# A change to a kernel

A Trainium2 kernel in raw Bass. Each change is traced through the code before it is run; then its result is given, and at the end why.

## The inputs

From the reference program:

~~~python
D_MODEL = 1024
BATCH = 1
SEQ = 512
DEPTH = 2
GRID_W = 64
CHUNK = 128
Q_BLOCK = 128
D_A = D_MODEL // 2
H_A = 8
HD_A = D_A // H_A
D_B = D_MODEL // 2
HEAD_DIM = 64
H_B = D_B // HEAD_DIM
KV_HEADS = 2
Q_PER_KV = H_B // KV_HEADS
D_KV = KV_HEADS * HEAD_DIM
ROPE_AXIS_DIM = HEAD_DIM // 2
ROPE_THETA = 10000.0
EPS = 1e-6
SPLITS = (D_A, D_A, D_A, D_B, D_KV, D_KV, D_B)
D_IN = sum(SPLITS)
D_MIX = D_A + D_B
DEPTH_2 = 1
N_META = 16
BLOCK = 128
PAD = BLOCK - N_META
SB_HEADS = 8
SB_WIDTH = SB_HEADS * HEAD_DIM
SWA_Q_HEADS = 16
SWA_KV_HEADS = 2
SWA_GROUP = SWA_Q_HEADS // SWA_KV_HEADS
SWA_WIDTH = SWA_Q_HEADS * HEAD_DIM
SWA_KV_WIDTH = SWA_KV_HEADS * HEAD_DIM
WINDOW = 128
RMS_EPS = 1e-6
SPLITS_2 = (SB_WIDTH, SB_WIDTH, SB_WIDTH, SWA_WIDTH, SWA_KV_WIDTH, SWA_KV_WIDTH, SB_WIDTH, SWA_WIDTH, D_MODEL, D_MODEL)
IN_COLS = sum(SPLITS_2)
_drawn_inputs = setup_inputs
def setup_inputs(seed=0):
    out = dict(first_inputs(seed))
    for name, value in second_inputs(seed + 1).items():
        if name != "x":
            out[name + "_2"] = value
    return out
def setup_inputs(seed=0):
    import zlib
    import numpy as np
    out = dict(_drawn_inputs(seed))
    spreads = {}
    factors = {'ln_a_b': 3.499,
     'q_norm_g': 8.0,
     'k_norm_g': 8.0,
     'meta_tokens_2': 4.277,
     'norm_gain_2': 8.0,
     'attn_sinks_2': 8.0,
     'final_norm_gain_2': 2.711}
    for name, (base, spread) in spreads.items():
        noise = np.random.default_rng([zlib.crc32(name.encode()), seed]).standard_normal(out[name].shape)
        drawn = base * np.exp(spread * noise) if base else spread * noise
        out[name] = __import__('jax').numpy.asarray(drawn.astype(out[name].dtype))
    for name, factor in factors.items():
        out[name] = (out[name] * factor).astype(out[name].dtype)
    return out
~~~

## The kernel

This version passes the check below. Parts that the changes do not touch are left out, as marked.

~~~python
import numpy as np
import concourse.bass as bass
from concourse import mybir
from contextlib import ExitStack
F32 = mybir.dt.float32
F32R = mybir.dt.float32r
ALU = mybir.AluOpType
ACT = mybir.ActivationFunctionType
AX = mybir.AxisListType
I32 = mybir.dt.int32
P = 128
SEQ, D = 512, 1024
NT, KT = SEQ // P, D // P
# ... lines 14 to 26 left out
UNITS_BY_SLAB = [6, 8, 12, 16, 20, 22, 24, 26, 28, 30, 31, 32, 36, 40, 47, 48]
UNITS = 48
CREDIT = 5
FIRST_UNITS = [(0, 0), (0, 1), (1, 0), (1, 1), (0, 2), (0, 3), (1, 2), (1, 3)]
TILE_UNITS = [3, 4, 7, 8]
TILE_AT = {3: 2, 4: 3}
LAST_UNITS = [(2, 0), (2, 1), (3, 0), (3, 1), (2, 2), (3, 2), (2, 3), (3, 3)]
OUT_UNITS = [3, 4, 6, 8]
RING = 2
DIN2 = 6400
META = 16
SB_Q, SB_K, SB_V, SW_Q, SW_K, SB_Z, SW_Z, G_SB, G_SW = 0, 512, 1024, 1536, 2560, 2816, 3328, 4352, 5376
# ... lines 39 to 45 stand in the diff
SLABS2 += [("w_branch_sb_2", 0, 4), ("w_branch_swa_2", 0, 8)]
for i in range(1, 4):
    SLABS2 += [("w_in_2", G_SB + 256 * i, 8)] * (i > 1)
# ... lines 49 to 58 stand in the diff
UNITS_BY_SLAB2 = [7, 10, 13, 15, 17, 21, 22, 24, 29, 33, 37, 41, 45] + [47 + 2 * i for i in range(20)] + \
                 [89, 93, 100, 101]
DVE_SLABS = [21, 24, 28, 32]
TURNS_AT = [(), (0,), (1, 2), (3, 4), (5, 6), (7, 8), (9,), ()]
GATE_STEPS = [2, 5, 8, 10, 13, 16, 18, 21, 24, 26, 29, 32, 34, 36, 40]
GATE_ENDS = [2, 5, 8, 11, 14]
GATE_SLAB_HI, GATE_SLAB_LOW = [3, 4, 6, 7], [4, 5, 7, 8]
BRANCH_HI, BRANCH_LOW = [9, 10], [12, 13]
Z_AT = [0, 512, 1024, 896]
Z_WIDTH = [512, 384, 256, 128]
Z_ALL = 1280
def insert_dim(ap, pos, n, step=0):
# ... lines 71 to 75 left out
def build(nc, a, out):
    with ExitStack() as ctx:
# ... lines 78 to 102 left out
        whi = [sb(f"whi{i}", [P, KT, 256], F32R) for i in range(RING)]
        wlo = [sb(f"wlo{i}", [P, KT, 256], F32R) for i in range(RING)]
        hhi = sb("hhi", [P, KT, SEQ], F32R)
        hlo = sb("hlo", [P, KT, SEQ], F32R)
# ... lines 107 to 216 left out
            return ps[:, b:b + 3, :].rearrange("p b n -> p (b n)")[:, 0:Z_ALL]
        def piece_of(ap, piece):
            a0, a1 = PIECES[piece]
            return ap[:, a0:a1]
        def key_tile(ap, j):
            return ap[..., Z_AT[j]:Z_AT[j] + Z_WIDTH[j]]
        def meta_keys(ap, h):
            return ap[:, 112 - META * h:240 - META * h]
        def stacked_values(t, part):
            v = vsb[:, t]
            return bass.AP(v.tensor, v.offset + 64 * part, [list(v.ap[0]), [2 * P, 4], [HD if part else 3 * HD, 2], [1, HD]])
# ... lines 228 to 234 stand in the diff
        def turn_bank(n):
            return ps[:, T_BANK + (n + n // 8 + 1) % 2, :]
        def inverse_bank(c):
            return ps[:, T_BANK + (9 * c + 9) % 2, :]
        def pair_sums(ap, c):
            return ap[:, 8 * (c % 2):8 * (c % 2) + 8]
        def wide(ap):
            return ap.rearrange("p (k a) n -> p k (a n)", a=2)
        def vn_buffer(t):
            return (t1[:], t2[:], sq[:, 0, :], sq[:, 1, :])[t]
        tri, tri_rest, ident_r = (consts_r[:, 128 * i:128 * i + 128] for i in range(3))
# ... lines 246 to 259 left out
        ps = ctx.enter_context(nc.psum_tensor("ps", [P, 8, SEQ], F32))
# ... lines 261 to 272 left out
        slab_split = sem("slab_split")
        unit_done = sem("unit_done")
# ... lines 275 to 319 left out
        z_tanh, gate_done = sem("z_tanh"), sem("gate_done")
        qk_hi, qk_lo = sem("qk_hi"), sem("qk_lo")
# ... lines 322 to 324 left out
        sp_hi, sp_lo = sem("sp_hi"), sem("sp_lo")
        z_summed = sem("z_summed")
        w_exp = sem("w_exp")
# ... lines 328 to 331 left out
        km_masked, kt_done, km_hi, km_lo = sem("km_masked"), sem("kt_done"), sem("km_hi"), sem("km_lo")
# ... lines 333 to 358 left out
        def _(sp):
# ... lines 360 to 417 left out
            def slab2(j):
                name, col, n = SLABS2[j]
                src = a[name][0].rearrange("(k p) n -> p k n", p=P)
                dst = raw[j % RING][:, 0:n, :]
                if j in HALF_K2:
                    at_, k0 = col // 512 * 512, 4 * (col // 256 % 2)
                    src, dst = src[:, k0:k0 + 4, at_:at_ + 512], wide(raw[j % RING])
# ... lines 425 to 446 left out
            for j in range(2, len(SLABS2)):
# ... lines 448 to 455 left out
        def _(pool):
# ... lines 457 to 507 left out
            def split2_lo(j):
                s, n = j % RING, SLABS2[j][2]
                pool.wait_ge(whi_done, DEPTH * SLABS + j + 1)
                pool.tensor_tensor(wlo[s][:, 0:n, :], raw[s][:, 0:n, :], whi[s][:, 0:n, :].bitcast(F32),
                                   ALU.subtract).then_inc(slab_split, 1)
            pool.wait_ge(meta_sq, 1)
            m = small2[0:META, 0:1]
            pool.tensor_tensor(m, m, eps_tile[0:META, 0:1], ALU.add).then_inc(meta_step, 1)
            pool.wait_ge(meta_step, 1)
            pool.tensor_tensor(small2[0:META, 1:2], m, minus_half[0:META, 0:1], ALU.pow).then_inc(meta_root, 1)
            pool.wait_ge(slab_split, DEPTH * SLABS + 2 * RING)
            def split2_hi(j, h):
                s, n = j % RING, SLABS2[j][2]
                pool.wait_ge(sp_lo, 2 * h + 4)
                pool.wait_ge(whi_done, DEPTH * SLABS + j)
                pool.wait_ge(w_loaded[s], 16 * (DEPTH * SLABS // RING + j // RING + 1))
                pool.wait_ge(unit_done, DEPTH * UNITS + CREDIT + UNITS_BY_SLAB2[j - 2])
# ... lines 525 to 530 stand in the diff
            pool.wait_ge(sp_lo, 16)
            pool.wait_ge(slab_split, DEPTH * SLABS + RING + 9)
            split2_lo(9)
            pool.wait_ge(sbo_done, 8)
            pool.memset(vwm[:].bitcast(F32), 0.0).then_inc(vw_clear, 1)
            for j in range(10, 18):
                if j in (13, 14):
                    continue
                if j == 15:
                    pool.wait_ge(slab_split, DEPTH * SLABS + RING + j)
                split2_lo(j)
            def window_gated(w):
# ... lines 543 to 546 left out
            def window_out_lo(w):
                n, u = w // 4, w % 4
                q = slice(n * P, n * P + P)
# ... lines 550 to 552 left out
            def part_low(j, n, parts, hi_part):
                s, k = j % RING, slice(2 * n, 2 * n + 2)
                pool.wait_ge(hi_part, n + 1)
                ins = pool.tensor_tensor(wlo[s][:, k, :], raw[s][:, k, :], whi[s][:, k, :].bitcast(F32), ALU.subtract)
# ... lines 557 to 578 left out
            for j in range(22, len(SLABS2)):
# ... lines 580 to 595 left out
        def _(act):
            act.dma_start(x[:, 0, 512:], a["x"][0, 0:P, 512:]).then_inc(x_loaded[0], 16)
            act.dma_start(norm_gain[:], rows_to_all(a["norm_gains"], 0, D)).then_inc(norm_loaded, 16)
            def split_hi(l, i):
# ... lines 600 to 604 left out
                act.wait_ge(unit_done, l * UNITS + before + CREDIT)
                if n == len(IN_SLABS):
                    act.activation(whi[s][:, 0:4, :], raw[s][:, 0:4, :], ACT.Copy).then_inc(mix_slab_hi, 1)
                    act.activation(whi[s][:, 4:8, :], raw[s][:, 4:8, :], ACT.Copy).then_inc(whi_done, 1)
                    return
                act.activation(whi[s][:, :, 0:w], raw[s][:, :, 0:w], ACT.Copy).then_inc(whi_done, 1)
            def first_slab_hi(l, i, piece):
                if piece == 0:
                    act.wait_ge(first_loaded, l * 16 + 16 * (i // SLABS) + 16)
                    act.wait_ge(unit_done, l * UNITS + UNITS_BY_SLAB[SLABS - RING] + UNITS * (i // SLABS - 1) + CREDIT)
                else:
                    act.wait_ge(w_loaded[0], l * (8 * SLABS) + 16 * (i // RING) + 16)
                k = slice(4 * piece, 4 * piece + 4)
                act.activation(whi[0][:, k, :], raw[0][:, k, :], ACT.Copy).then_inc(whi_done if piece else first_hi, 1)
            def transposed_x(l, ahead, t):
                for half in range(2):
                    act.wait_ge(tr_done, l * 47 + ahead * 47 + 2 * t + half + 1)
                    act.activation(hhi[:, 4 * half:4 * half + 4, t * P:t * P + P],
# ... lines 623 to 648 left out
            with act.Fori(0, DEPTH) as l:
                transposed_x(l, 0, 3)
                def q_copy(t):
                    act.wait_ge(unit_done, l * UNITS + CREDIT + TILE_UNITS[t])
# ... lines 653 to 662 left out
                for t in range(0, NT, 2):
                    act.wait_ge(unit_done, l * UNITS + CREDIT + 8 + t + 2)
# ... lines 665 to 700 left out
                for c in range(4):
                    act.wait_ge(unit_done, l * UNITS + CREDIT + 20 + c + 1)
# ... lines 703 to 728 left out
                def tanh_ga(h):
                    c = h - 4
                    act.wait_ge(unit_done, l * UNITS + CREDIT + 28 + c + 1)
# ... lines 732 to 734 left out
                def copy_low_part(h):
                    d, other = (slice(64 * e, 64 * e + 64) for e in (h % 2, 1 - h % 2))
# ... lines 737 to 778 left out
                def sum_out(j, t):
                    act.wait_ge(unit_done, l * UNITS + CREDIT + (36 + t + 1 if j == 0 else 40 + OUT_UNITS[t]))
# ... lines 781 to 808 left out
            def split2(j):
                s, n = j % RING, SLABS2[j][2]
                act.wait_ge(w_loaded[s], 16 * (DEPTH * SLABS // RING + j // RING + 1))
                act.wait_ge(unit_done, base + (UNITS_BY_SLAB2[j - 2] if j >= 2 else (UNITS_BY_SLAB[14] - UNITS, 0)[j]))
                act.activation(whi[s][:, 0:n, :], raw[s][:, 0:n, :], ACT.Copy).then_inc(whi_done, 1)
            def unit(n):
                act.wait_ge(unit_done, base + n)
# ... lines 816 to 823 left out
            split2(2)
# ... lines 825 to 827 left out
            split2(3)
# ... lines 829 to 835 left out
            def qk_parts(i):
                c, f = i // 2, QK_BANK[i]
                unit(QK_UNIT[i])
                if c >= 2:
                    act.wait_ge(z_made, 2 * (c - 1))
                for e in range(2):
                    r = slice(64 * e, 64 * e + 64)
                    if i % 2 == 0:
                        for half in range(2):
                            last = copy(qsb[64 * half:64 * half + 64, 2 * (c % 2) + e, 0, :], ps[r, f, :], HD ** -0.5)
                    else:
                        last = copy(ksb[r, 2 * (c % 2) + e, :], ps[r, f, :])
                    last.then_inc(qk_hi, 1)
            def meta_keys_hi(n):
                act.wait_ge(kt_done, n + 1)
                for e in range(2):
                    r = slice(64 * e, 64 * e + 64)
                    last = copy(kmp[r, 4 * n + e:4 * n + 4:2, :], meta_key_columns(n)[r])
                last.then_inc(km_hi, 1)
            qk_parts(1)
            qk_parts(3)
            split2(4)
            qk_parts(0)
            meta_keys_hi(0)
            qk_parts(2)
            split2(5)
# ... lines 862 to 869 left out
            def terms_hi(h):
                if h:
                    act.wait_ge(terms_read, h)
                for n in range(2):
                    act.wait_ge(sp_done, 2 * h + n + 1)
                    copy(piece_of(spr[:, 0, :], n), piece_of(sp_[:, h % 2, :], n)).then_inc(sp_hi, 1)
            def copy_low_part(h):
                d, other = (slice(64 * e, 64 * e + 64) for e in (h % 2, 1 - h % 2))
                act.wait_ge(sbo_done, h + 1)
                copy(ymain[d, h // 2, :], ps[other, stick_bank(h, 2), :]).then_inc(sbo_copied, 1)
            stick_terms(0, 1)
            stick_terms(0, 0)
# ... lines 882 to 888 stand in the diff
                act.wait_ge(z_summed, h + 1)
                act.wait_ge(sp_lo, 2 * h + 2)
                act.activation(sp_[:, h % 2, :], scores(h), ACT.Exp).then_inc(w_exp, 1)
                if h == 0:
# ... lines 893 to 905 stand in the diff
            copy(zraw[:], zm).then_inc(zraw_copied, 1)
            link(act.activation(spm[:], zm, ACT.Abs))
            link(act.activation(spm[:], spm[:], ACT.Exp, scale=-1.0))
            act.activation(spm[:], spm[:], ACT.Ln, bias=1.0).then_inc(ln_meta, 1)
            act.wait_ge(sp_meta, 1)
            copy(sprm[:, 0, :], spm[:]).then_inc(sprm_hi, 1)
            act.wait_ge(sbo_done, 8)
            for i in range(2):
                unit(24 + 2 * i + 2)
                copy(tokw[:, 2 * i:2 * i + 2, 1024:1280],
                     ps[:, i, :].rearrange("p (t n) -> p t n", t=2)).then_inc(tokw_copied, 1)
# ... lines 917 to 922 left out
            split2(10)
# ... lines 924 to 928 left out
            for half in range(2):
                split2(11 + 2 * half)
# ... lines 931 to 933 left out
                split2(12 + 2 * half)
            def tokens_transposed_hi(p):
# ... lines 936 to 941 left out
                else:
                    cols = slice(META, META + SEQ) if i == 8 else slice(0, META)
# ... lines 944 to 948 left out
            for c in range(8):
                unit(45 + c + 1)
                if c >= 2:
                    act.wait_ge(gate_done, 4 + c - 1)
# ... lines 953 to 955 left out
                if c % 2 == 1 and c < 7:
                    split2(15 + c // 2)
# ... lines 958 to 979 left out
            split2(18)
# ... lines 981 to 984 left out
            def part_hi(j, n, parts, hi_part):
                s, k = j % RING, slice(2 * n, 2 * n + 2)
                if n == 0:
                    act.wait_ge(w_loaded[s], 16 * (DEPTH * SLABS // RING + j // RING + 1))
                    act.wait_ge(unit_done, base + UNITS_BY_SLAB2[j - 2])
                ins = act.activation(whi[s][:, k, :], raw[s][:, k, :], ACT.Copy)
# ... lines 991 to 994 left out
            def other_half(w):
# ... lines 996 to 998 left out
                for e in range(2):
                    r, o = slice(64 * e, 64 * e + 64), slice(64 - 64 * e, 128 - 64 * e)
# ... lines 1001 to 1006 left out
            for w in range(17):
                if w:
                    transposed_hi(w - 1)
                if w == 15:
                    split2(21)
# ... lines 1012 to 1027 left out
            split2(22)
            split2(23)
            for g in range(1, 4):
                j = 17 + 4 * g
                for k in range(2) if g > 1 else (1,):
# ... lines 1033 to 1037 left out
                    split2(j + 2 + k)
                split2(j + 4)
                split2(j + 5)
            split2(35)
            split2(36)
# ... lines 1043 to 1058 left out
        def _(dve):
# ... lines 1060 to 1067 left out
            def first_slab_low(l, i, piece):
# ... lines 1069 to 1073 left out
                k = slice(4 * piece, 4 * piece + 4)
                dve.tensor_tensor(wlo[0][:, k, :], raw[0][:, k, :], whi[0][:, k, :].bitcast(F32),
                                  ALU.subtract).then_inc(slab_split if piece else first_low, 1)
            def transposed_x(l, ahead, t, halves=(0, 1)):
                for half in halves:
                    dve.wait_ge(h_hi, l * 8 + ahead * 8 + 2 * t + half + 1)
                    k, n = slice(4 * half, 4 * half + 4), slice(t * P, t * P + P)
                    dve.tensor_tensor(hlo[:, k, n], ps[:, 2 * t + half, :].rearrange("p (k n) -> p k n", k=4),
                                      hhi[:, k, n].bitcast(F32), ALU.subtract).then_inc(h_ready, 1)
            def slab_low(l, i):
# ... lines 1084 to 1087 left out
                dve.tensor_tensor(wlo[s][:, :, 0:w], raw[s][:, :, 0:w], whi[s][:, :, 0:w].bitcast(F32),
# ... lines 1089 to 1102 left out
            with dve.Fori(0, DEPTH) as l:
# ... lines 1104 to 1115 left out
                for i in range(2):
                    gain = insert_dim(qk_gain[:, i, :], 1, NT)
                    dve.tensor_tensor(rope_g[:, i, 0], rope[:, 0], gain, ALU.mult)
                    for half in range(2):
                        o, sn = by_half(rope_g[:, i, 1])[:, :, :, half, :], by_half(rope[:, 1])[:, :, :, half, :]
                        last = dve.tensor_tensor(o, sn, by_half(gain)[:, :, :, 1 - half, :], ALU.mult)
# ... lines 1122 to 1153 left out
                def transposed_low(j):
# ... lines 1155 to 1160 left out
                    else:
                        dve.wait_ge(thi_done, l * 46 + 14)
                        for g in range(2):
                            for half in range(2):
                                last = dve.tensor_tensor(kll[64 * half:64 * half + 64, g, :], b[64 * g:64 * g + 64],
# ... lines 1166 to 1190 left out
                for t in range(NT):
                    dve.wait_ge(unit_done, l * UNITS + CREDIT + 16 + t + 1)
# ... lines 1193 to 1196 left out
                for lo, hi in ((v_hi_lo[:, :, :, 64:128], v_hi_lo[:, :, :, 0:64]),
                               (v_lo_hi[:, :, :, 0:64], v_lo_hi[:, :, :, 64:128])):
                    last = dve.tensor_tensor(lo, tok[:, :, 640:768].rearrange("p t (g d) -> p t g d", g=2),
# ... lines 1200 to 1215 left out
                def read_head(h):
                    d = slice(64 * (h % 2), 64 * (h % 2) + 64)
# ... lines 1218 to 1239 left out
                def gated_mix(h):
                    c = h % 4
                    if h < 4:
                        dve.wait_ge(unit_done, l * UNITS + CREDIT + 24 + h + 1)
# ... lines 1244 to 1271 left out
                def mix_slab_low_of(piece):
# ... lines 1273 to 1277 left out
                    k = slice(4 * piece, 4 * piece + 4)
                    dve.tensor_tensor(wlo[0][:, k, :], raw[0][:, k, :], whi[0][:, k, :].bitcast(F32), ALU.subtract)\
# ... lines 1280 to 1391 left out
            dve.wait_ge(unit_done, base + 10)
# ... lines 1393 to 1396 left out
            def stick_gate(c):
                dve.wait_ge(z_tanh, c + 1)
                dve.scalar_tensor_tensor(gate_sb[:, c, :], gate_sb[:, c, :], 2.0, ps[:, GATE_BANK[c], :], ALU.mult,
                                         ALU.mult).then_inc(gate_done, 1)
            def qk_parts(i):
                c, f = i // 2, QK_BANK[i]
                for e in range(2):
                    dve.wait_ge(qk_hi, 2 * QK_PLACE[i] + e + 1)
                    slot = 2 * (c % 2) + e
                    r, o = slice(64 * e, 64 * e + 64), slice(64 - 64 * e, 128 - 64 * e)
                    if i % 2 == 0:
                        for half in range(2):
                            last = low(qsb[64 * half:64 * half + 64, slot, 1, :], ps[r, f, :], qsb[r, slot, 0, :],
                                       HD ** -0.5)
                    else:
                        last = low(ksb[o, slot, :], ps[r, f, :], ksb[r, slot, :])
                last.then_inc(qk_lo, 1)
            def meta_keys_masked(n):
                dve.wait_ge(unit_done, base + (13, 19)[n])
                masked(yb2[:, 256 * n:256 * n + 256], meta_key_tokens(n), 4 * n, 4).then_inc(km_masked, 1)
            def meta_keys_lo(n):
                dve.wait_ge(km_hi, n + 1)
                for e in range(2):
                    r, o = slice(64 * e, 64 * e + 64), slice(64 - 64 * e, 128 - 64 * e)
                    mine = slice(4 * n + e, 4 * n + 4, 2)
                    last = low(kmp[o, mine, :], meta_key_columns(n)[r], kmp[r, mine, :])
                last.then_inc(km_lo, 1)
            def slab2_low(j):
                dve.wait_ge(whi_done, DEPTH * SLABS + j + 1)
                dve.wait_ge(slab_split, DEPTH * SLABS + RING + j)
                low(wlo[j % RING][:], raw[j % RING][:], whi[j % RING][:]).then_inc(slab_split, 1)
            qk_parts(1)
            qk_parts(3)
            meta_keys_masked(0)
            qk_parts(0)
            meta_keys_lo(0)
            qk_parts(2)
            def sb_read(h):
                d = slice(64 * (h % 2), 64 * (h % 2) + 64)
# ... lines 1436 to 1461 left out
            slab2_low(6)
            for h in range(8):
                v = sp_[:, h % 2, :]
                if 1 <= h < 7:
                    stick_softplus(h + 1, 1)
                dve.wait_ge(w_exp, h + 1)
                link(dve.tensor_copy(wr[:, 0, :], v))
                low(wr[:, 1, :], v, wr[:, 0, :]).then_inc(w_lo, 1)
                if h == 0:
                    stick_softplus(1, 1)
                if h == 1:
                    meta_keys_masked(1)
                if h < 7:
# ... lines 1475 to 1486 stand in the diff
                    dve.scalar_tensor_tensor(spm[:], zm, 0.0, spm[:], ALU.max, ALU.add).then_inc(sp_meta, 1)
# ... lines 1488 to 1495 stand in the diff
                    dve.wait_ge(sprm_lo, 1)
                    dve.tensor_tensor(spm[:], ps[:, SUM_BANK, :], zraw[:], ALU.add).then_inc(meta_z, 1)
            dve.wait_ge(meta_exp, 1)
            split(wrm[:, 0, :], wrm[:, 1, :], spm[:]).then_inc(wrm_lo, 1)
            def stick_out(c):
                dve.wait_ge(metao_done, c + 1)
                dve.wait_ge(gate_done, c + 1)
                dve.wait_ge(sbo_read, 8)
                link(dve.tensor_tensor(yb2[:], ps[:, 4 + c, :], ymain[:, c, :], ALU.add))
                link(dve.scalar_tensor_tensor(yb2[:], yb2[:], 0.5, gate_sb[:, c, :], ALU.mult, ALU.mult))
                split(ysb[:, 0, c, :], ysb[:, 1, c, :], yb2[:]).then_inc(ysb_ready, 1)
                dve.wait_ge(ysb_ready, c + 1)
            dve.wait_ge(vw_hi, 1)
            for g in range(2):
                d = slice(1152 + 64 * g, 1216 + 64 * g)
# ... lines 1511 to 1527 left out
            for half in range(2):
                for t in range(NT):
                    dve.wait_ge(tokw_copied, 3 + 4 * half + t + 1)
                    rotate(tokw[:, t, 512 * half:512 * half + 512], rope[:, 0, t, :], rope[:, 1, t, :], P, None)
                    if (half, t) == (0, 3):
                        slab2_low(13)
# ... lines 1534 to 1537 left out
            slab2_low(14)
            def tokens_transposed_lo(p):
# ... lines 1540 to 1545 left out
                else:
                    cols = slice(META, META + SEQ) if i == 8 else slice(0, META)
# ... lines 1548 to 1553 left out
            for c in range(8):
                dve.wait_ge(z_tanh, 4 + c + 1)
                dve.scalar_tensor_tensor(gate_sw[:, c, :], tgz(c), 1.0, ps[:, 6 + c % 2, :], ALU.add, ALU.mult)\
                   .then_inc(gate_done, 1)
# ... lines 1558 to 1563 left out
            def window_out(w):
# ... lines 1565 to 1567 left out
                for e in range(2):
                    r = slice(64 * e, 64 * e + 64)
                    o = ps[r, 6, :].rearrange("p (c e n) -> p c e n", c=2, e=2)[:, :, e, :]
                    last = dve.tensor_tensor(yw[r, w % 2], o, other_part[r, w % 2], ALU.add)
# ... lines 1572 to 1597 left out
            for w in range(18):
                if w < 16:
                    window_norm(w)
                if w == 0:
                    slab2_low(18)
# ... lines 1603 to 1606 left out
                if w == 15:
                    slab2_low(21)
# ... lines 1609 to 1611 left out
            for g in range(4):
                if g:
                    slab2_low(DVE_SLABS[g])
                for c in (2 * g, 2 * g + 1):
                    dve.wait_ge(g_tanh, 4 * g + 2 + c % 2 + 1)
                    for k in range(2):
                        dve.wait_ge(unit_done, base + 53 + 8 * g + (4 if g else 6) + 2 * k + c % 2 + 1)
# ... lines 1619 to 1624 left out
            slab2_low(36)
# ... lines 1626 to 1634 left out
            for t in range(3):
                dve.wait_ge(unit_done, base + 93 + OUT_UNITS[t])
# ... lines 1637 to 1642 left out
            dve.wait_ge(unit_done, base + 93 + OUT_UNITS[3])
# ... lines 1644 to 1648 left out
        def _(pe):
            def product(out_ap, lhi, llo, rhi, rlo, n, first=True, last=True):
                for k in range(n):
                    pe.matmul(out_ap, lhsT=lhi(k), rhs=rhi(k), start=first and k == 0, stop=False, skip_group_check=True)
                    pe.matmul(out_ap, lhsT=lhi(k), rhs=rlo(k), start=False, stop=False, skip_group_check=True)
                    m = pe.matmul(out_ap, lhsT=llo(k), rhs=rhi(k), start=False, stop=last and k == n - 1,
                                  skip_group_check=True)
                return m
# ... lines 1657 to 1664 left out
            pe.sem_inc(unit_done, CREDIT)
# ... lines 1666 to 1674 left out
            with pe.Fori(0, DEPTH) as l:
                def slab_here(i):
                    pe.wait_ge(slab_split, l * SLABS + RING + i + 1)
                def by_token(i, t, out_ap):
                    s, w = i % RING, IN_SLABS[i][1]
                    product(out_ap, lambda k: hhi[:, k, t * P:t * P + P], lambda k: hlo[:, k, t * P:t * P + P],
                            lambda k: whi[s][:, k, 0:w], lambda k: wlo[s][:, k, 0:w], KT).then_inc(unit_done, 1)
                def by_token_half(i, half, t):
                    s = i % RING
                    hi, lo = wide(whi[s]), wide(wlo[s])
                    m = None
                    for at_ in (0, 2):
                        if (i, t) == (0, 0):
                            pe.wait_ge(*((slab_split, l * SLABS + RING + 1) if at_ else (first_low, l + 1)))
                        m = product(ps[:, t, :], lambda k: hhi[:, 4 * half + at_ + k, t * P:t * P + P],
                                    lambda k: hlo[:, 4 * half + at_ + k, t * P:t * P + P], lambda k: hi[:, at_ + k, :],
                                    lambda k: lo[:, at_ + k, :], 2, first=half == 0 and at_ == 0,
                                    last=half == 1 and at_ == 2)
                    m.then_inc(unit_done, 1)
                def by_column(i, col, bank, part=None):
                    s = i % RING
                    ks = range(KT) if part is None else range(4 * part, 4 * part + 4)
                    for k in ks:
                        wh, wl = whi[s][:, k, col:col + P], wlo[s][:, k, col:col + P]
                        pe.matmul(ps[:, bank, :], lhsT=wh, rhs=hhi[:, k, :], start=k == 0, stop=False)
                        pe.matmul(ps[:, bank, :], lhsT=wh, rhs=hlo[:, k, :], start=False, stop=False)
                        m = pe.matmul(ps[:, bank, :], lhsT=wl, rhs=hhi[:, k, :], start=False, stop=k == KT - 1)
                    if part != 0:
                        m.then_inc(unit_done, 1)
# ... lines 1704 to 1752 left out
                for i in range(8):
# ... lines 1754 to 1761 left out
                    for j in range(2):
                        t = 2 * half + j
                        o = ps[:, F_BANK + i % 2, 256 * j:256 * j + 256]
                        m = product(o, lambda k: vn[:, 0, t, c * P:c * P + P], lambda k: vn[:, 1, t, c * P:c * P + P],
# ... lines 1766 to 1822 left out
                for i, t, piece in halves_of_two + [(i, t, None) for i, t in whole]:
# ... lines 1824 to 1838 left out
                    tt = slice(t * P, t * P + P)
                    o = ps[:, 2 * t + i // 2, :]
                    hi, lo = wide(whi[i % RING]), wide(wlo[i % RING])
                    for n in range(4) if piece is None else (2 * piece, 2 * piece + 1):
# ... lines 1843 to 1845 left out
                        m = product(o, lambda _: yh[:, tt], lambda _: yl[:, tt], lambda _: hi[:, n, :],
                                    lambda _: lo[:, n, :], 1, first=i % 2 == 0 and n == 0, last=i % 2 == 1 and n == 3)
                    if piece != 0:
                        m.then_inc(unit_done, 1)
            def slab2_here(j):
                pe.wait_ge(slab_split, DEPTH * SLABS + RING + j + 1)
            def tokens(j, t, out_ap):
                s, tt = j % RING, slice(t * P, t * P + P)
                product(out_ap, lambda k: hhi[:, k, tt], lambda k: hlo[:, k, tt],
                        lambda k: whi[s][:, k, :], lambda k: wlo[s][:, k, :], KT).then_inc(unit_done, 1)
            def tokens_half(j, half, t):
                s, tt = j % RING, slice(t * P, t * P + P)
                hi, lo = wide(whi[s]), wide(wlo[s])
                m = None
                for at_ in (0, 2):
                    if (j, t) == (0, 0):
                        pe.wait_ge(*((slab_split, DEPTH * SLABS + RING + 1) if at_ else (first_low, DEPTH + 1)))
                    m = product(ps[:, t, :], lambda k: hhi[:, 4 * half + at_ + k, tt],
                                lambda k: hlo[:, 4 * half + at_ + k, tt], lambda k: hi[:, at_ + k, :],
                                lambda k: lo[:, at_ + k, :], 2, first=half == 0 and at_ == 0, last=half == 1 and at_ == 2)
                m.then_inc(unit_done, 1)
            def meta_values(j):
                hi, lo = wide(whi[j % RING]), wide(wlo[j % RING])
                rows = lambda part, k: hm[:, part, 4 * j + k, :, :].rearrange("p a n -> p (a n)")
                product(ps[:, 6, :], lambda k: rows(0, k), lambda k: rows(1, k), lambda k: hi[:, k, :],
                        lambda k: lo[:, k, :], 4, first=j == 0, last=j == 1).then_inc(unit_done, 1)
            def meta_tokens(j, out_ap, copies=8):
                s = j % RING
                rows = lambda part, k: hm[:, part, k, 0:copies, :].rearrange("p a n -> p (a n)")
                product(out_ap, lambda k: rows(0, k), lambda k: rows(1, k),
                        lambda k: whi[s][:, k, :], lambda k: wlo[s][:, k, :], KT).then_inc(unit_done, 1)
            def columns(j, half, out_ap, rhi=None, rlo=None):
# ... lines 1878 to 1883 stand in the diff
                if (j, t) == (1, 0):
                    slab2_here(j)
                pe.wait_ge(h_ready, 8 * DEPTH + 2 * t + 1 + j)
                if (j, t) == (0, 3):
                    pe.wait_ge(start_done, 1)
                    for k in range(KT):
                        m = pe.matmul(ps[:, 6, META * k:META * k + META], lhsT=meta_row[:, k * P:k * P + P],
                                      rhs=ident[0:META, 0:META], is_transpose=True)
                    m.then_inc(mt_done, 1)
                tokens_half(j, j, t)
                if t == 3:
                    if j == 0:
                        pe.wait_ge(hm_ready, 1)
                    meta_values(j)
            def qk_unit(i):
                c = i // 2
                slab2_here(QK_SLAB[i])
# ... lines 1901 to 1907 stand in the diff
                for c in range(2):
                    m = pe.matmul(meta_key_columns(n)[:, c, :], lhsT=yb2[:, 256 * n + P * c:256 * n + P * c + P],
                                  rhs=ident[:], is_transpose=True)
                m.then_inc(kt_done, 1)
            def gate_unit(c):
                slab2_here(4 + 3 * (c // 2))
                pe.wait_ge(*[(qk_lo, 3), (qk_lo, 3), (w_exp, 5), (w_exp, 6)][c])
                columns(4 + 3 * (c // 2), c % 2, ps[:, GATE_BANK[c], :]).then_inc(unit_done, 1)
            def z_cols(h, j, frm):
                at_ = Z_AT[j] % SEQ
                return ps[:, stick_bank(h, Z_AT[j] // SEQ), at_ + P * (frm - j):at_ + Z_WIDTH[j]]
            def stick_slot(h):
                return 2 * ((h // 2) % 2) + h % 2
            def stick_meta_scores(h):
                pe.wait_ge(qk_lo, (3, 4, 4, 4, 6, 6, 8, 8)[h])
# ... lines 1923 to 1936 stand in the diff
                    pe.wait_ge(gate_done, h - 3)
                if j == 2 and h >= 2:
                    pe.wait_ge(sbo_read, h - 1)
                slot = stick_slot(h)
                k, q = ksb[:, slot, P * j:P * j + P], qsb[:, slot, :, P * j:]
                pe.matmul(z_cols(h, j, j), lhsT=k, rhs=q[:, 0], start=j < 3, stop=False, skip_group_check=True)
                if (h, j) == (0, 0):
                    pe.wait_ge(consts_ready, 1)
                pe.matmul(z_cols(h, j, j)[:, 0:P], lhsT=ident_r, rhs=mask_sb, start=False, stop=False,
# ... lines 1946 to 1952 stand in the diff
                tile_scores(h, 3)
                tile_scores(h, 2).then_inc(z_made, 1)
            def stick_sums(h):
                def add(to, j, part, last=False):
                    return pe.matmul(z_cols(h, to, j), lhsT=tri if to == j else tri_rest,
                                     rhs=key_tile(spr[:, part, :], j), start=False, stop=last, skip_group_check=True)
                pe.wait_ge(sp_lo, 2 * h + 1)
                for part in range(2):
                    for j in (3, 2, 1):
                        add(j, j, part, part == 1)
                        add(j - 1, j, part)
# ... lines 1964 to 1966 left out
                for part in range(2):
                    m = pe.matmul(ps[:, SUM_BANK, :], lhsT=meta_keys(ones_meta, h), rhs=key_tile(spr[:, part, :], 0),
# ... lines 1969 to 1971 left out
                pe.wait_ge(w_lo, h + 1)
                for j in range(NT):
                    for part in range(2):
                        m = pe.matmul(ps[:, stick_bank(h, 2), P * j:], lhsT=vsb[:, j, h, :],
                                      rhs=wr[:, part, Z_AT[j]:Z_AT[j] + Z_WIDTH[j]], start=j == 0 and part == 0,
                                      stop=j == NT - 1 and part == 1, skip_group_check=True)
                m.then_inc(sbo_done, 1)
            qk_unit(1)
            qk_unit(3)
            pe.wait_ge(sv_lo, 4)
            meta_tokens(2, meta_key_tokens(0))
# ... lines 1983 to 1990 stand in the diff
                if 1 <= h < 7:
                    first_scores(h + 1)
# ... lines 1993 to 2005 stand in the diff
                    if h == 6:
                        slab2_here(8)
                        pe.wait_ge(w_exp, 7)
                    for t in (2 * h - 12, 2 * h - 11):
                        tokens(8, t, ps[:, t // 2, 256 * (t % 2):256 * (t % 2) + 256])
# ... lines 2011 to 2018 stand in the diff
                m = pe.matmul(ps[:, SUM_BANK, :], lhsT=tri_meta, rhs=sprm[:, part, :], start=False, stop=part == 1,
                              skip_group_check=True)
            m.then_inc(meta_summed, 1)
            def stick_meta_values():
                pe.wait_ge(wrm_lo, 1)
                for c in range(4):
                    product(ps[:, 4 + c, :], lambda k: vsm[:, 0, c, :], lambda k: vsm[:, 1, c, :],
                            lambda k: wrm[:, 0, :], lambda k: wrm[:, 1, :], 1).then_inc(metao_done, 1)
            for j in range(9, 13):
                slab2_here(j)
                for t in range(NT):
# ... lines 2030 to 2050 left out
            for c in range(8):
                if c % 2 == 0:
                    slab2_here(13 + c // 2)
                if c < 2:
                    pe.wait_ge(ysb_ready, 4)
                else:
                    pe.wait_ge(gate_done, 4 + c - 1)
                columns(13 + c // 2, c % 2, ps[:, 6 + c % 2, :]).then_inc(unit_done, 1)
# ... lines 2059 to 2103 left out
            def merge_gate(i, k):
                s, cc = (17 + i // 2) % RING, slice(P * (i % 2), P * (i % 2) + P)
                if k == 0:
                    slab2_here(17 + i // 2)
                    if i:
                        pe.wait_ge(g_tanh, i)
                m = product(ps[:, 7, :], lambda _: whi[s][:, k, cc], lambda _: wlo[s][:, k, cc],
                            lambda _: hhi[:, k, :], lambda _: hlo[:, k, :], 1, first=k == 0, last=k == KT - 1)
                if k == KT - 1:
                    m.then_inc(unit_done, 1)
            window_scores(0)
            window_scores(1)
            pe.wait_ge(gate_done, 12)
# ... lines 2117 to 2120 left out
            for w in range(17):
# ... lines 2122 to 2126 left out
                elif w >= 15:
                    slab2_here(20)
                    pe.wait_ge(ysb_ready, 4)
                    pe.wait_ge(sw_exp, 14 + w)
                    stick_branch(20, w - 15).then_inc(unit_done, 1)
# ... lines 2132 to 2138 left out
            slab2_here(21)
            pe.wait_ge(sw_exp, 32)
            for part in range(2):
                for e in range(2):
                    cc = slice(P * e, P * e + P)
                    for k in range(4 * part, 4 * part + 4):
                        if e == 0 and k in (0, 4, 6):
                            pe.wait_ge(ysw_ready, {0: 14, 4: 15, 6: 16}[k])
                        m = product(ps[:, 2 + e, :], lambda _: whi[21 % RING][:, k, cc], lambda _: wlo[21 % RING][:, k, cc],
                                    lambda _: qw[:, 2 * k, :], lambda _: qw[:, 2 * k + 1, :], 1, first=k == 0,
                                    last=k == KT - 1)
                    if part:
                        m.then_inc(unit_done, 1)
            for g in range(1, 4):
                for k in range(1 if g == 1 else 0, 4):
                    j = 17 + 4 * g + k
                    slab2_here(j)
                    for e in range(2):
# ... lines 2157 to 2171 left out
                        m.then_inc(unit_done, 1)
            for i, t in [(i, t) for i in range(2) for t in range(NT)] + LAST_UNITS:
                if t == 0:
                    slab2_here(33 + i)
                tt = slice(t * P, t * P + P)
                o = ps[:, 2 * t + i // 2, :]
                hi, lo = wide(whi[(33 + i) % RING]), wide(wlo[(33 + i) % RING])
                if (i, t) == (0, 0):
                    pe.wait_ge(merged, 7)
                for n in range(4):
# ... lines 2182 to 2184 left out
                    m = product(o, lambda _: mg[:, 0, c, tt], lambda _: mg[:, 1, c, tt], lambda _: hi[:, n, :],
                                lambda _: lo[:, n, :], 1, first=c == 0, last=c == KT - 1)
                m.then_inc(unit_done, 1)
# ... lines 2188 to 2213 left out
def kernel(**inputs):
    import concourse.bacc as bacc
    from concourse.bass_utils import run_bass_kernel_spmd
    def lay(nc):
        arrays, aps = {}, {}
        data = {n: inputs[n] for n in ["x", "w_in", "w_out", "post_g", "ln_a_g", "ln_a_b", "spatial_w",
                                       "spatial_b", "q_norm_g", "k_norm_g", "w_in_2", "w_branch_sb_2",
# ... lines 2221 to 2240 left out
~~~

## The check

Each version is built for the chip and then run in the instruction-level simulator with its race detector on. The run must end, and the outputs must be finite and agree with the reference within bounds. A version can fail by a data race, a semaphore race, a deadlock, NaN or inf, wrong values, a read of memory that it has not written, or a refusal by the build. The simulator fills memory that was never written with NaN and refuses most reads of bytes that still belong to an earlier tile. The race detector takes semaphore waits and drains, with what follows from them, as order. Queue order serves between TensorE's matmuls and transposes, except in the row-tile case below; on another engine it does not order a compute instruction's write after an earlier compute instruction's read, whatever the distance. It also counts as data races, when nothing orders them, two engines on one PSUM bank and 32-partition quadrant, reads included; two matmuls from different row tiles of one tiling mode into one bank and quadrant; and two Pool instructions in which different Q7 cores both read or both write the same 16 partitions, the cores being counted from each operand's start partition. A wait on an engine's compute instruction covers its earlier compute instructions. Most reads of SBUF or PSUM bytes last written under another tensor's name are refused, padding included.

## Change 1, to the kernel above

~~~diff
--- before.py
+++ after.py
@@ -39,7 +39,7 @@
 HALF_K2 = (0, 1, 9, 10, 11, 12, 33, 34, 35, 36)
 SLABS2 = [("w_in_2", SB_V, 8), ("w_in_2", SB_V + 256, 8)]
 SLABS2 += [("w_in_2", SB_K, 8), ("w_in_2", SB_Q, 8), ("w_in_2", SB_Z, 8)]
-SLABS2 += [("w_in_2", SB_Q + 256, 8), ("w_in_2", SB_K + 256, 8), ("w_in_2", SB_Z + 256, 8)]
+SLABS2 += [("w_in_2", SB_K + 256, 8), ("w_in_2", SB_Q + 256, 8), ("w_in_2", SB_Z + 256, 8)]
 SLABS2 += [("w_in_2", SW_K, 8)]
 SLABS2 += [("w_in_2", SW_Q + 256 * i, 8) for i in range(4)] + [("w_in_2", SW_Z + 256 * i, 8) for i in range(4)]
 SLABS2 += [("w_in_2", G_SB, 8), ("w_in_2", G_SW, 8), ("w_in_2", G_SB + 256, 8)]
@@ -49,10 +49,11 @@
     SLABS2 += [("w_in_2", G_SW + 256 * i, 8), ("w_branch_sb_2", 256 * i, 4), ("w_branch_swa_2", 256 * i, 8)]
 SLABS2 += [("w_out_2", 256 * i, 8) for i in range(4)]
 QK_FIRST = [1, 3, 0, 2]
-QK_UNIT = [14, 11, 15, 12, 18, 20, 21, 22]
-QK_PLACE = [2, 0, 3, 1, 4, 5, 6, 7]
-QK_SLAB = [3, 2, 3, 2, 5, 6, 5, 6]
-QK_BANK = [4, 5, 6, 7, 1, 5, 1, 5]
+QK_LATER = [5, 4, 7, 6]
+QK_UNIT = [14, 11, 15, 12, 20, 18, 22, 21]
+QK_PLACE = [2, 0, 3, 1, 5, 4, 7, 6]
+QK_SLAB = [3, 2, 3, 2, 6, 5, 6, 5]
+QK_BANK = [4, 5, 6, 7, 5, 1, 5, 1]
 GATE_UNIT = [16, 17, 23, 24]
 GATE_BANK = [4, 5, 1, 5]
 SUM_BANK, META_BANK = 3, 7
@@ -228,7 +229,7 @@
         def by_pairs(ap):
             return ap.rearrange("p (c e d) -> p c e d", c=4, e=2)
         def meta_key_tokens(n):
-            return ps[:, (SUM_BANK, 4)[n], 0:256]
+            return ps[:, SUM_BANK, 0:256] if n == 0 else ps[:, 6, 256:512]
         def meta_key_columns(n):
             b = ps[:, (SUM_BANK, 4)[n], 256:512]
             return b.rearrange("p (c n) -> p c n", c=2)
@@ -525,6 +526,7 @@
                 pool.tensor_copy(whi[s][:, 0:n, :], raw[s][:, 0:n, :]).then_inc(whi_done, 1)
             for j in range(2, 6):
                 split2_lo(j)
+            split2_hi(6, -1)
             split2_hi(7, 2)
             split2_hi(8, 3)
             split2_hi(9, 5)
@@ -882,7 +884,6 @@
             terms_hi(0)
             gate_terms(0)
             gate_terms(1)
-            split2(6)
             for h in range(8):
                 if 1 <= h < 7:
                     stick_terms(h + 1, 1)
@@ -893,13 +894,13 @@
                     stick_terms(1, 1)
                 if h < 7:
                     stick_terms(h + 1, 0)
+                    if h == 1:
+                        meta_keys_hi(1)
                     terms_hi(h + 1)
                     if h < 4:
-                        qk_parts(4 + h)
+                        qk_parts(QK_LATER[h])
                     if h in (4, 5):
                         gate_terms(h - 2)
-                    if h == 1:
-                        meta_keys_hi(1)
                     copy_low_part(h)
             zm = ps[:, META_BANK, :]
             act.wait_ge(z_made, 8)
@@ -1475,12 +1476,12 @@
                     stick_softplus(h + 1, 0)
                     stick_totals(h + 1)
                     terms_lo(h + 1)
+                    if h == 1:
+                        meta_keys_lo(1)
                     if h < 4:
-                        qk_parts(4 + h)
+                        qk_parts(QK_LATER[h])
                     if h in (4, 5):
                         stick_gate(h - 2)
-                    if h == 1:
-                        meta_keys_lo(1)
                 else:
                     zm = ps[:, META_BANK, :]
                     dve.wait_ge(ln_meta, 1)
@@ -1488,8 +1489,8 @@
                     dve.wait_ge(sprm_hi, 1)
                     low(sprm[:, 1, :], spm[:], sprm[:, 0, :]).then_inc(sprm_lo, 1)
                 sb_read(h)
-                if h in (3, 4):
-                    slab2_low(4 + h)
+                if h in (2, 4):
+                    slab2_low(6 + h // 2)
                 if h == 7:
                     dve.wait_ge(meta_summed, 1)
                     dve.wait_ge(zraw_copied, 1)
@@ -1878,6 +1879,11 @@
                 s, cc = j % RING, slice(P * half, P * half + P)
                 return product(out_ap, lambda k: whi[s][:, k, cc], lambda k: wlo[s][:, k, cc],
                                rhi or (lambda k: hhi[:, k, :]), rlo or (lambda k: hlo[:, k, :]), SLABS2[j][2])
+            def half_columns(j, half, k_half, out_ap):
+                s, cc, k0 = j % RING, slice(P * half, P * half + P), 4 * k_half
+                return product(out_ap, lambda k: whi[s][:, k0 + k, cc], lambda k: wlo[s][:, k0 + k, cc],
+                               lambda k: hhi[:, k0 + k, :], lambda k: hlo[:, k0 + k, :], 4, first=k_half == 0,
+                               last=k_half == 1)
             for n, (j, t) in enumerate(FIRST_UNITS):
                 if n in TILE_AT:
                     x_transposed(DEPTH, 0, TILE_AT[n])
@@ -1901,7 +1907,12 @@
                 if i == 2:
                     pe.wait_ge(sv_lo, 5)
                 elif i >= 4:
-                    pe.wait_ge(w_exp, i - 3)
+                    pe.wait_ge(w_exp, QK_PLACE[i] - 3)
+                if i == QK_LATER[1]:
+                    half_columns(QK_SLAB[i], c % 2, 0, ps[:, QK_BANK[i], :])
+                    meta_keys_turned(1)
+                    half_columns(QK_SLAB[i], c % 2, 1, ps[:, QK_BANK[i], :]).then_inc(unit_done, 1)
+                    return
                 columns(QK_SLAB[i], c % 2, ps[:, QK_BANK[i], :]).then_inc(unit_done, 1)
             def meta_keys_turned(n):
                 pe.wait_ge(km_masked, n + 1)
@@ -1923,14 +1934,12 @@
                 pe.wait_ge(km_lo, 1 if h < 3 else 2)
                 if h == 0:
                     pe.wait_ge(sv_lo, 4)
-                if h == 1:
-                    pe.wait_ge(gate_done, 1)
                 for part in range(2):
                     pe.matmul(ps[:, META_BANK, :], lhsT=kmp[:, h, :], rhs=qsb[:, stick_slot(h), part, :],
                               start=h == 0 and part == 0, stop=False, skip_group_check=True)
             def tile_scores(h, j):
-                if j == 1 and h == 1:
-                    pe.wait_ge(gate_done, 2)
+                if j < 2 and h == 1:
+                    pe.wait_ge(gate_done, j + 1)
                 if j == 1 and 2 <= h < 6:
                     pe.wait_ge(qk_lo, 3 + h)
                 if j == 1 and h >= 6:
@@ -1946,7 +1955,7 @@
                           skip_group_check=True)
                 return pe.matmul(z_cols(h, j, j), lhsT=k, rhs=q[:, 1], start=False, stop=True, skip_group_check=True)
             def first_scores(h):
-                stick_meta_scores(h)
+                pe.wait_ge(qk_lo, (3, 4, 4, 4, 6, 6, 8, 8)[h])
                 tile_scores(h, 0).then_inc(z_first, 1)
             def other_scores(h):
                 tile_scores(h, 1)
@@ -1983,8 +1992,10 @@
             qk_unit(0)
             meta_keys_turned(0)
             qk_unit(2)
+            stick_meta_scores(0)
             first_scores(0)
             other_scores(0)
+            stick_meta_scores(1)
             gate_unit(0)
             gate_unit(1)
             for h in range(8):
@@ -1993,13 +2004,17 @@
                 stick_sums(h)
                 if h == 0:
                     first_scores(1)
+                if h == 2:
+                    stick_meta_scores(3)
                 if h < 7:
                     other_scores(h + 1)
+                if h < 6 and h != 1:
+                    stick_meta_scores(h + 2)
                 if h == 1:
-                    pe.wait_ge(w_exp, 2)
-                    meta_tokens(6, meta_key_tokens(1))
+                    slab2_here(5)
+                    meta_tokens(5, meta_key_tokens(1))
                 if h < 4:
-                    qk_unit(4 + h)
+                    qk_unit(QK_LATER[h])
                 if h in (4, 5):
                     gate_unit(h - 2)
                 if h >= 6:
@@ -2011,8 +2026,6 @@
                     if h == 7:
                         pe.wait_ge(sbo_read, 7)
                         meta_tokens(8, ps[0:META, 2, 0:256], 1)
-                if h == 1:
-                    meta_keys_turned(1)
                 stick_values(h)
             pe.wait_ge(sprm_lo, 1)
             for part in range(2):
~~~

### Trace

1. The hunks, in order.
   - `SLABS2`: slab 5 becomes SB_K+256 and slab 6 becomes SB_Q+256.
   - `QK_LATER`, `QK_UNIT`, `QK_PLACE`, `QK_SLAB` and `QK_BANK` are renumbered for i = 4..7.
   - `meta_key_tokens(1)` moves from bank 4, columns 0:256, to bank 6, columns 256:512. `meta_key_columns(1)` stays in bank 4, columns 256:512.
   - Pool gains `split2_hi(6, -1)`, and ACT loses `split2(6)` (whi, whi_done).
   - ACT and DVE move `meta_keys_hi(1)`/`meta_keys_lo(1)` earlier within h = 1 and follow `QK_LATER`.
   - DVE's `slab2_low(7)` moves to h = 2, and `slab2_low(8)` stays at h = 4.
   - PE adds `half_columns`. `qk_unit` waits on `w_exp` by place and puts `meta_keys_turned(1)` between two halves.
   - `first_scores` no longer calls `stick_meta_scores`. It keeps only the `qk_lo` wait, and the meta scores (bank 7) are placed separately.
   - `gate_done` 1 moves into `tile_scores(1, 0)`.
   - At h = 1, `pe.wait_ge(w_exp, 2)` becomes `slab2_here(5)`, with `meta_tokens(5, ...)`.

2. Are the tables consistent? The order at h = 0..3 is i = 5, 4, 7, 6. Units: 18 for i = 5, 19 for the meta tokens, 20 for i = 4, 21 for i = 7, 22 for i = 6. This matches `QK_UNIT`. Odd i is K, which is now slab 5, and even i is Q, slab 6. Slab 5's last use is unit 21, and slab 7 waits for `UNITS_BY_SLAB2[5]` = 21. Slab 6's last use is 22, and slab 8 waits for 22. Places 4, 5, 6, 7 go to i = 5, 4, 7, 6, matching. The tables close.

3. Does moving the slab 6 split to Pool hang or confuse counts? `split2_hi(6, -1)` waits for `sp_lo` 2, `whi_done` +6 and unit `UNITS_BY_SLAB2[4]` = 17, which is `gate_unit(1)`, issued before the head loop. It raises `whi_done` to +7, which Pool's own slab 7 then waits for. DVE's `slab2_low(6)` stands before its head loop and needs +7. The `sp_lo` increments for head 0 must come from DVE before it; those lines are left out, but the former slab order already put head 0's terms first. PE reaches unit 17 without needing slab 6. Both operands are SBUF, legal for Pool. `slab2_low(7)` at h = 2 needs `sp_lo` 8, given by `terms_lo(3)` just above it, and unit 21 from PE at h = 2. No cycle is seen here.

4. Are all meta scores issued once, before their slots are reused? Heads 0 and 1 come before the loop, 2 at h = 0, 3 and 4 at h = 2, then 5, 6, 7 at h = 3, 4, 5. Head 3 stands before `other_scores(3)`, whose increment makes `z_made` 4, and ACT's `qk_parts` for c = 3 waits for that 4. Heads 0 and 1 precede `z_made` 2. The first one carries `start`, the later ones accumulate in bank 7. This closes by TensorE queue order and `z_made`.

5. Can `meta_keys_turned(1)` deadlock inside `qk_unit(4)`? It needs `km_masked` 2. DVE gives that after `w_exp` 2 and unit 19. ACT gives `w_exp` 2 after `z_summed` 2 and `sp_lo` 4, both issued earlier. ACT's `meta_keys_hi(1)` waits for `kt_done` 2 only after that exp. The chain ends.

6. Is bank 6 free when PE writes the meta tokens? At h = 1, PE runs `first_scores(2)`, `stick_sums(1)`, `other_scores(2)`, then `slab2_here(5)` and `meta_tokens(5, meta_key_tokens(1))`. Head 1's scores use banks 4, 5 and 6: `Z_ALL` is 1280, so the last 256 columns lie in bank 6, columns 0:256. ACT reads them in `act.activation(sp_[:, h % 2, :], scores(h), ACT.Exp)` after `z_summed` 2, and its completion is `w_exp` 2. The columns 256:512 are disjoint from 0:256, but the Trainium skill's PSUM page says collisions go by bank and 32-partition quadrant, so disjoint columns do not help.

7. Does another PE wait cover that exp? In `other_scores(2)`, `tile_scores(2, 1)` waits for `qk_lo` 5, which DVE raises in its h = 0 iteration, before its own `w_exp` 2 wait. `tile_scores(2, 2)` waits for `sbo_read` 1, also from DVE at h = 0. `slab2_here(5)` is an old split. The first PE wait for `w_exp` 2 is in `qk_unit(QK_LATER[1])`, place 5 − 3 = 2, after the token matmuls. The removed line was exactly this wait. Some lines of `stick_sums` are left out, but they stand around the additions that ACT's exp itself needs; the printed lines order nothing here. PE's write and ACT's read of bank 6 are unordered.

8. Is bank 4 protected before head 3 is scored? The old `first_scores(3)` went through `stick_meta_scores(3)`, with `pe.wait_ge(km_lo, 1 if h < 3 else 2)`. That held back `tile_scores(3, 0)`, which writes all 512 columns of bank 4. Now `first_scores(3)` runs at the top of h = 2 with only `qk_lo` 4, met long before. `stick_meta_scores(3)`, with `km_lo` 2, comes after it and after `stick_sums(2)`.

9. Who may still be reading bank 4 then? `meta_keys_hi(1)` on ACT and `meta_keys_lo(1)` on DVE read `meta_key_columns(1)`, bank 4, columns 256:512. PE's waits between `kt_done` 2 and `first_scores(3)` are those in `stick_values(1)`, `w_lo` 2. DVE raises `w_lo` 2 before `meta_keys_masked(1)`, hence before either read. `tile_scores(3, 0)` has no wait of its own: its conditions name h == 1, j == 1, j == 2 or (h, j) == (0, 0). So this write also has no edge to either read, and could clobber the keys too.

10. Do the remaining bank moves close? i = 5 in bank 1 waits for `w_exp` 1, i = 4 in bank 5 for 2, i = 7 in bank 1 for 3, and i = 6 in bank 5 for 4. Each is the exp that frees that bank. `tile_scores(h, 1)` with `qk_lo` 3 + h guards the re-use for h = 2..5. These are sound.

11. Weighing: the bank 6 overlap of step 7 comes first and rests on a removed wait. The bank 4 write of step 9 is a second gap of the same kind. Both lack ordering whatever the timing, and the detector judges by ordering. A value error would be reported only after these. The forecast is a data race, seen as a PSUM conflict between TensorE and ScalarE (or VectorE).

Verdict before the run: it fails with a data race (chance of passing: 4 in 100).

### Result

The version failed with a data race.

~~~text
PsumBankConflict: PSUM bank conflict (core 0): PE WRITE(ps) and the earlier Activation READ(ps) both use PSUM bank 6, partitions 0-31, and nothing orders them: the earlier instruction is Activation instruction #404 and engine PE is only synchronized with Activation instructions through #400.
Prior Instruction I-1698 : ACT Activation wait:S[sp_lo]>=4 out=[dt.float32@sp_109_set+1280:[[2560, 128], [1, 1280]]] in=[dt.float32@ps_set+2048:[[4096, 128], [1, 1280]], 0, 1, 0] func=ActivationFunctionType.Exp  update:S[w_exp]++1
Current Instruction I-6310 :  PE Matmult wait:S[slab_split]>=40 out=[dt.float32@ps_set+3328:[[4096, 128], [1, 256]]] in=[dt.float32r@whi1_54_set:[[2048, 128], [1, 256]], dt.float32r@hm_98_set:[[2048, 128], [1, 128]]] start_tensor_calc=True stop_tensor_calc=False tile_size=(128, 128) tile_position=(0, 0) 
~~~

## Trying a fix

Steps 6 and 7 found it: PE's `meta_tokens(5, ...)` writes bank 6 while head 1's Exp (#404, `w_exp`) reads it; PE is synchronized only through #400. Restore `w_exp` 2 there. Step 9's gap at bank 4 needs `km_lo` 2 before `first_scores(3)`.

~~~diff
--- before.py
+++ after.py
@@ -1956,4 +1956,6 @@
                 return pe.matmul(z_cols(h, j, j), lhsT=k, rhs=q[:, 1], start=False, stop=True, skip_group_check=True)
             def first_scores(h):
+                if h == 3:
+                    pe.wait_ge(km_lo, 2)
                 pe.wait_ge(qk_lo, (3, 4, 4, 4, 6, 6, 8, 8)[h])
                 tile_scores(h, 0).then_inc(z_first, 1)
@@ -2013,4 +2015,5 @@
                 if h == 1:
                     slab2_here(5)
+                    pe.wait_ge(w_exp, 2)
                     meta_tokens(5, meta_key_tokens(1))
                 if h < 4:
~~~

Both PSUM writes then follow the readers: `w_exp` 2 completes the bank 6 exp, and `km_lo` 2 follows DVE's read and, through `km_hi` 2, ACT's. Their producers need only PE work issued earlier, so no cycle appears. The moved Pool split and the slab order still rest partly on left-out lines, where a hidden second fault could remain. That risk is moderate. Chance of passing: 82 in 100.

The patched version passed the check.

The run confirms that the patched version, not run on a chip, is ordered as the check asks. The restored `w_exp` wait cures the reported fault. The `km_lo` wait fills a gap that the printed code shows, but no run tested it alone. The new bank, slab order and Pool split stay. The tokens no longer overlap head 1's exp, nor `first_scores(3)` the key reads. Moving `stick_meta_scores(3)` before `first_scores(3)` would also supply `km_lo` 2.

## Why change 1 failed

The deciding rule, stated by the check and by the Trainium skill's PSUM page, goes by bank and 32-partition quadrant, so disjoint columns do not separate two engines. Before the change, `pe.wait_ge(w_exp, 2)` protected the tokens, and the `km_lo` wait inside `stick_meta_scores(3)` protected bank 4.

A chip would be harmed if the two overlapped in time: the PSUM page gives a `PSUM_COLLISION` error and mostly wrong data for the reader. Not run.

The trace in hindsight. The forecast of the trace was right. Steps 6 and 7 decided it, and the message confirms the engines, the bank and the head (`sp_lo` 4). It also settles step 7's doubt about the left-out lines of `stick_sums`. The placement of head 1 in banks 4 to 6 rested on an unprinted `stick_bank`, and the read's offset of 2048 elements, the start of bank 4, confirms it. Step 3 also leaned on left-out lines, and the patched version's pass bears it out.

The second gap, in steps 8 and 9, is real by the printed code, but no run reported it: the first run stopped at bank 6, and the patched version already has the `km_lo` 2 wait.

To carry over. When a PE write is moved to another PSUM bank and its wait is dropped or replaced, list every other engine that may still read or write any column of the new bank in the same 32-partition quadrants, and find the wait that orders the write after that access. When a call is taken out of a helper, list the waits it carried for the instructions that came after it.
